# A change to a kernel

A Trainium2 kernel in raw Bass. Each change is traced through the code before it is run; then its result is given, and at the end why.

## The inputs

From the reference program:

~~~python
D_MODEL = 1024
BATCH = 1
SEQ = 512
DEPTH = 1
D_PLE = 256
HEAD_DIM = 64
ROPE_DIM = HEAD_DIM // 4
ROPE_THETA = 500000.0
N_HEADS_A = 8
N_HEADS_B = 8
WIDTH_A = N_HEADS_A * HEAD_DIM
WIDTH_B = N_HEADS_B * HEAD_DIM
N_IDX_HEADS = 8
IDX_DIM = 64
TOPK_MAX = 256
Q_BLOCK = 128
EPS = 1e-6
NEG = -1e30
SPLITS = (WIDTH_A, HEAD_DIM, HEAD_DIM, WIDTH_A,
          N_IDX_HEADS * IDX_DIM, IDX_DIM, N_IDX_HEADS,
          WIDTH_B, WIDTH_B, WIDTH_B, N_HEADS_B, WIDTH_B)
D_IN = sum(SPLITS)
ROPE_THETA_2 = 10000.0
BLOCK = 128
SWA_HEADS = 8
SWA_KV_HEADS = 2
SWA_GROUP = SWA_HEADS // SWA_KV_HEADS
WINDOW = 128
MLA_HEADS = 8
MLA_NOPE_DIM = 64
MLA_ROPE_DIM = 32
MLA_V_DIM = 64
MLA_QK_DIM = MLA_NOPE_DIM + MLA_ROPE_DIM
Q_LORA_RANK = 384
KV_LORA_RANK = 256
D_FF = -(-8 * D_MODEL // (3 * 256)) * 256
IN_WIDTH = int(sum(IN_SIZES))
IN_OFFSETS = [int(v) for v in np.cumsum(IN_SIZES)[:-1]]
_drawn_inputs = setup_inputs
def setup_inputs(seed=0):
    out = dict(first_inputs(seed))
    for name, value in second_inputs(seed + 1).items():
        if name != "x":
            out[name + "_2"] = value
    return out
def setup_inputs(seed=0):
    import zlib
    import numpy as np
    out = dict(_drawn_inputs(seed))
    spreads = {}
    factors = {'g_post': 4.427,
     'g_ple': 4.707,
     'mix_norm_g_2': 8.0,
     'swa_sinks_2': 182.463,
     'q_norm_g_2': 8.0,
     'kv_norm_g_2': 8.0,
     'ffn_norm_g_2': 5.708,
     'final_norm_g_2': 23.931}
    for name, (base, spread) in spreads.items():
        noise = np.random.default_rng([zlib.crc32(name.encode()), seed]).standard_normal(out[name].shape)
        drawn = base * np.exp(spread * noise) if base else spread * noise
        out[name] = __import__('jax').numpy.asarray(drawn.astype(out[name].dtype))
    for name, factor in factors.items():
        out[name] = (out[name] * factor).astype(out[name].dtype)
    return out
~~~

## The kernel

This version passes the check below. Parts that the changes do not touch are left out, as marked.

~~~python
from contextlib import ExitStack
import numpy as np
import concourse.bass as bass
from concourse import mybir
F32 = mybir.dt.float32
F32R = mybir.dt.float32r
BF16 = mybir.dt.bfloat16
ALU = mybir.AluOpType
ACT = mybir.ActivationFunctionType
P = 128
S = 512
NB = S // P
D = 1024
KD = D // P
DH = 64
H = 8
WA = H * DH
TOPK = min(256, S // 4)
EPS = 1e-6
NEG = -1e30
TAKEN = -3e38
D_PLE = 256
QR, KVR, MR = 384, 256, 32
MQK = DH + MR
DFF = 2816
CH = 2048
O_QA, O_KA, O_GA, O_QI, O_KI = 0, 512, 640, 1152, 1664
O_QB, O_KB, O_VB, O_FB, O_GB = 1736, 2248, 2760, 3272, 3280
O2_Q, O2_KV, O2_QL, O2_KVL, O2_GA, O2_GB = 0, 512, 768, 1152, 1440, 2464
SM_W = 208
SM_KI, SM_WI, SM_FB, SM_KA, SM_VA = 0, 64, 72, 80, 144
_C = {}
_at = 0
for _n, _w in (("ident", P), ("cum", 3 * P + S), ("cos1", NB * 8), ("sin1", NB * 8), ("cos2", NB * 32),
               ("sin2", NB * 32), ("cos3", NB * 16), ("sin3", NB * 16), ("band", 2 * P), ("causal", 3 * P + P)):
    _C[_n] = (_at, _w)
    _at += _w
CST_W = _at
GV = {"pre": 0, "post": 8, "ple": 16, "mix": 24, "ffn": 32, "q": 40, "kv": 43}
GV_W = 45
def constants():
    f = np.float32
    c = np.zeros((P, CST_W), f)
    q = np.arange(P)[:, None]
    def put(name, a):
        o, w = _C[name]
        c[:, o:o + w] = a
    put("ident", np.eye(P, dtype=f))
    k = np.arange(4 * P)[None, :] - 3 * P
    put("causal", np.where(k <= q, 0, NEG).astype(f))
    k = np.arange(3 * P + S)[None, :] - 3 * P
    put("cum", np.where(k >= q, 1, 0).astype(f))
    kj = np.arange(2 * P)[None, :]
    diff = q - kj + P
    put("band", np.where((diff >= 0) & (diff < P), 0, NEG).astype(f))
    pos = (np.arange(NB)[None, :, None] * P + np.arange(P)[:, None, None]).astype(f)
    for n, half, freqs in (
        ("1", 8, f(500000.0) ** (-np.arange(8, dtype=f) / f(8))),
        ("2", 32, f(10000.0) ** (-np.arange(0, 64, 2, dtype=f) / f(64))),
        ("3", 16, f(10000.0) ** (-np.arange(0, 32, 2, dtype=f) / f(32))),
    ):
        ang = (pos * freqs.astype(f)[None, None, :]).astype(f)
        put("cos" + n, np.cos(ang).reshape(P, NB * half))
        put("sin" + n, np.sin(ang).reshape(P, NB * half))
    return c
def plan_weights():
    chunks, units = [], {}
    def unit(name, rows, per, pieces):
        first, n = len(chunks), sum(w for _, _, w in pieces)
        sizes = per if isinstance(per, list) else [per] * (rows // P // per)
        k = 0
        for size in sizes:
            off, ps = 0, []
            for arr, col, w in pieces:
                ps.append((arr, k * P, col, w, off))
                off += w
            assert size * n <= CH
            chunks.append((size, n, ps, k))
            k += size
        units[name] = (first, len(sizes), rows // P, n)
    w1, w2 = "w_in", "w_in_2"
    unit("qi", D, [1, 1, 2, 4], [(w1, O_QI, WA)])
    unit("sm", D, 8, [(w1, O_KI, 72), (w1, O_FB, 8), (w1, O_KA, 128)])
    unit("qb", D, 4, [(w1, O_QB, WA)])
    unit("kb", D, 4, [(w1, O_KB, WA)])
    unit("vb", D, 4, [(w1, O_VB, WA)])
    unit("ga", D, 4, [(w1, O_GA, WA)])
    unit("qa", D, 4, [(w1, O_QA, WA)])
    unit("gb", D, 4, [(w1, O_GB, WA)])
    for i in range(4):
        unit(f"m{i}", D, 4, [("w_merge", 512 * i, 512)])
    for i in range(2):
        for n, arr in (("ya", "w_branch_a"), ("yb", "w_branch_b")):
# ... lines 94 to 113 left out
        for n, arr in (("za", "w_o_swa_2"), ("zb", "w_o_mla_2")):
# ... lines 115 to 121 left out
CHUNKS, UNITS = plan_weights()
LAST_OF = {f + n - 1: name for name, (f, n, _, _) in UNITS.items()}
class Attn:
    def __init__(self, name, index, keys):
        self.name, self.index = name, index
        self.units = [(h, b) for h in range(H) for b in range(NB)]
        self.keys = keys
    def queries(self, kb):
        seen = [b for b in range(NB) if self.keys(b)[0] <= kb < self.keys(b)[1]]
        return seen[0], seen[-1] + 1
def causal_keys(b):
    return 0, b + 1
def band_keys(b):
    return max(b - 1, 0), b + 1
ATT = {n: Attn(n, i, k) for i, (n, k) in enumerate((("fox", causal_keys), ("dsa", causal_keys),
                                                    ("swa", band_keys), ("mla", causal_keys)))}
NU = NB * H
SIDE = {"fox": ("ga", "qa"), "dsa": ("m0", "m1"), "swa": ("n0", "n1"), "mla": ("n2", "n3")}
def side_steps(unit, groups):
    first, n, _, _ = UNITS[unit]
    return [(c, j, k) for tiles in groups for c in range(first, first + n) for j in tiles
            for k in range(CHUNKS[c][0])]
SIDE_ALL, SIDE_FROM, SIDE_NEXT = 32, 2, 38
SIDE_FIRST = {"fox": 8, "dsa": 8, "swa": 8, "mla": 16}
SIDE_TAIL = {"fox": (29, 2), "dsa": (29, 2), "swa": (29, 2), "mla": (22, 1)}
SIDE_SPLIT = {"fox": (20, 27), "dsa": (20, 27), "swa": (20, 27), "mla": (12, 19)}
def side_count(name, i):
    first, (start, per) = SIDE_FIRST[name], SIDE_TAIL[name]
    done = first + min(SIDE_ALL - first, max(0, i - SIDE_FROM + 1))
    return done + per * max(0, i - start + 1)
def side_end(name, tile):
    step = 12 + 4 * (tile % 2) + 16 * (tile // 2)
    return next(i for i in range(NU + 9) if side_count(name, i) >= step)
PAIR_HI_AT, PAIR_LO_AT = {1: 1, 5: 2, 13: 3}, {0: 1, 3: 2, 11: 3}
ROUNDS_FIRST, ROUNDS_NEXT = 10, 3
PT_W = NB * (NB + 1)
RING = 5
LAG_R, LAG_T, LAG_HI, LAG_LO, LAG_PV = 2, 4, 4, 5, 8
# ... lines 160 to 162 left out
    def fill(stage, banks):
        use[stage] = []
        for b in banks:
            use[stage].append((b, count[b]))
            count[b] += 1
    four = [0, 1, 2, 3]
    def attention(name):
        a = ATT[name]
        use[name + ".l"], use[name + ".t"], use[name + ".o"] = [], [], []
        for i in range(NU):
            for stage, b in ((".l", (4, 5)[i % 2]), (".t", (6, 7, 3)[i % 3])):
                use[name + stage].append((b, count[b]))
                count[b] += 1
        for h in range(H):
            use[name + ".o"].append((0, count[0]))
            count[0] += 1
        fill(SIDE[name][0], [1, 2, 1, 2])
        fill(SIDE[name][1], [1, 2, 4, 5])
# ... lines 181 to 212 left out
USE = plan_banks()
def build(nc, dram, out):
    ctx = ExitStack()
    with ctx:
        def sb(name, shape, dt=F32):
            return ctx.enter_context(nc.sbuf_tensor(name, shape, dt))
        def sem(name):
            return ctx.enter_context(nc.semaphore(name))
        def place(name, offset, shape, dt=F32):
            with ExitStack() as st:
                if offset:
                    st.enter_context(nc.sbuf_tensor("below_" + name, [P, int(offset * 256)], F32))
                return st.enter_context(nc.sbuf_tensor(name, shape, dt))
# ... lines 226 to 229 left out
        ones = sb("ones", [P, P])
        gv = sb("gv", [P, GV_W])
# ... lines 232 to 239 left out
        qs = sb("qs", [P, 2, H])
        sb("pad", [P, 104])
        w_raw = sb("w_raw", [P, 2, CH])
        w_hi = sb("w_hi", [P, 2, CH], F32R)
        w_lo = sb("w_lo", [P, 2, CH], F32R)
        aH = sb("aH", [P, KD, S], F32R)
        aL = sb("aL", [P, KD, S], F32R)
# ... lines 247 to 250 left out
        xT = place("xT", 0, [P, KD, S])
# ... lines 252 to 258 left out
        sm = place("sm", 94, [P, NB, SM_W])
# ... lines 260 to 314 left out
        NF = DFF // P
# ... lines 316 to 320 left out
        def tab(name):
            o, w = _C[name]
            return cst[:, o - P:o - P + w]
        def rope_tab(name, half):
            return tab(name).rearrange("p (b f) -> p b f", b=NB)
        bank = [ctx.enter_context(nc.psum_tensor(f"bank{i}", [P, S], F32)) for i in range(8)]
        filled = [sem(f"filled{i}") for i in range(8)]
        emptied = [sem(f"emptied{i}") for i in range(8)]
        w_landed = [sem(f"w_landed{i}") for i in range(2)]
        w_hi_ready, w_lo_ready, w_used = sem("w_hi_ready"), sem("w_lo_ready"), sem("w_used")
        x_landed = [sem(f"x_landed{i}") for i in range(4)]
        gains_landed, cst_landed, small_landed, p_landed = sem("gains_landed"), sem("cst_landed"), sem("small_landed"), sem("p_landed")
        ones_ready, half_ready = sem("ones_ready"), sem("half_ready")
        sq_ready, sum_ready, rt_ready = sem("sq_ready"), sem("sum_ready"), sem("rt_ready")
        diag_ready = sem("diag_ready")
        a_hi_ready, a_lo_ready = sem("a_hi_ready"), sem("a_lo_ready")
        roped, kr_copied = sem("roped"), sem("kr_copied")
        logf_ready, cum_stored = sem("logf_ready"), sem("cum_stored")
        cum_landed = [sem(f"cum_landed{i}") for i in range(2)]
        lf_in, lf_ln = sem("lf_in"), sem("lf_ln")
# ... lines 341 to 360 left out
        x_dram = nc.dram_tensor("x_scratch", (P, KD * S), F32, kind="Internal").ap()
        cum_dram = nc.dram_tensor("cum_scratch", (H, S), F32, kind="Internal").ap()
        def pair_hi(part, j):
            return ((tQ, tK)[part][:, :], (qbT, kbT)[part][:, 0, :], (tQ, tK)[part][:, :], (qbT, kbT)[part][:, 1, :])[j].bitcast(F32R)
        def pair_lo(part, j):
            return (qbT, kbT)[part][:, j, :].bitcast(F32R)
        def att_done(name):
            b, n = USE[name + ".o"][H - 1]
            return emptied[b], n + 1
        def wait_filled(eng, stage, i):
            b, n = USE[stage][i]
            eng.wait_ge(filled[b], n + 1)
        def wait_emptied(eng, stage, i):
            b, n = USE[stage][i]
            eng.wait_ge(emptied[b], n + 1)
        def bank_of(stage, i):
            return bank[USE[stage][i][0]]
        def empties(ins, stage, i):
            ins.then_inc(emptied[USE[stage][i][0]], 1)
        def wait_used(eng, c):
            if c in LAST_OF:
                wait_filled(eng, LAST_OF[c], len(USE[LAST_OF[c]]) - 1)
            else:
                eng.wait_ge(w_used, sum(1 for i in range(c + 1) if i not in LAST_OF))
        def p_place(a, h, kb, b):
            if a.keys is band_keys:
                return 2 * NB * (h % 2) + kb + b
            return NB * kb + b if h % 2 == 0 else NB * NB - (NB + 1) * kb + b
        def p_order(a, h, b):
            k0, k1 = a.keys(b)
            return sorted(range(k0, k1), key=lambda kb: p_place(a, h, kb, b))
        def p_views(a, i, pt, part):
            h, b = a.units[i]
            at = [p_place(a, h, kb, b) for kb in p_order(a, h, b)]
            step = at[1] - at[0] if len(at) > 1 else 1
            return pt[:, part, at[0]:at[-1] + 1:step, :]
        def t_view(a, i):
            h, b = a.units[i]
            n = (a.keys(b)[1] - a.keys(b)[0]) * P
            return bank_of(a.name + ".t", i)[:, 0:n].rearrange("p (k q) -> p k q", q=P)
        def w_view(buf, c):
            per, n, _, _ = CHUNKS[c]
            return buf[:, c % 2, 0:per * n].rearrange("p (k n) -> p k n", n=n)
        landed, total = [], [0, 0]
        for c, (_, _, ps, _) in enumerate(CHUNKS):
            total[c % 2] += 16 * len(ps)
            landed.append(total[c % 2])
        block = ctx.enter_context(nc.Block())
        @block.sync
        def _(sp_):
            sp_.dma_start(gv[:], dram["gains"]).then_inc(gains_landed, 16)
            xv = dram["xT"].rearrange("(k p) t -> p k t", p=P)
            def load(c):
                if c >= 2:
                    sp_.wait_ge(w_hi_ready, c - 1)
                    sp_.wait_ge(w_lo_ready, c - 1)
                per, n, ps, _ = CHUNKS[c]
                v = w_view(w_raw, c)
                for arr, r0, c0, w, off in ps:
                    src = dram[arr][0, r0:r0 + per * P, c0:c0 + w].rearrange("(k p) n -> p k n", p=P)
                    sp_.dma_start(v[:, :, off:off + w], src).then_inc(w_landed[c % 2], 16)
            def load_cum(h):
                sp_.dma_start(cB[:, h % 2, :], cum_dram[h:h + 1, :].broadcast_to([P, S])).then_inc(cum_landed[h % 2], 16)
            def stack_head(h):
                sp_.wait_ge(pair_hi_ready, 2 * (h // 2) + 2)
                sp_.wait_ge(pair_lo_ready, 2 * (h // 2) + 2)
                r = slice(DH * (h % 2), DH * (h % 2) + DH)
                hi, lo = ([f(p, h // 2)[r, :] for p in range(2)] for f in (pair_hi, pair_lo))
                for dst, top, bottom in ((fQ[:, h % 2, :], hi[0], lo[0]), (fK[:, h % 2, 0, :], hi[1], hi[1]),
                                         (fK[:, h % 2, 1, :], lo[1], lo[1])):
                    sp_.dma_start(dst[0:DH].bitcast(F32), top.bitcast(F32)).then_inc(head_landed[h % 2], 16)
                    sp_.dma_start(dst[DH:P].bitcast(F32), bottom.bitcast(F32)).then_inc(head_landed[h % 2], 16)
            for i in range(4):
                sp_.dma_start(xT[:, 2 * i:2 * i + 2, :], xv[:, 2 * i:2 * i + 2, :]).then_inc(x_landed[i], 16)
                if i < 2:
                    load(i)
            sp_.dma_start(bfg[:], dram["b_forget"].broadcast_to([P, H])).then_inc(small_landed, 16)
            sp_.dma_start(snk[:, 0, :], dram["swa_sinks_2"].broadcast_to([P, H])).then_inc(small_landed, 16)
            for c in range(2, len(CHUNKS)):
                load(c)
                if c == UNITS["qi"][0] + 2:
                    sp_.dma_start(ident[:], dram["cst"][:, 0:P]).then_inc(cst_landed, 16)
                    sp_.dma_start(cst[:], dram["cst"][:, P:]).then_inc(cst_landed, 16)
                if c == UNITS["vb"][0]:
                    wait_emptied(sp_, "cum", 0)
                    sp_.dma_start(cum_dram, cT[:, :]).then_inc(cum_stored, 16)
                    sp_.wait_ge(cum_stored, 16)
                    for h in range(2):
                        load_cum(h)
                if c == UNITS["ga"][0] + 1:
# ... lines 451 to 457 left out
                if c == UNITS["wo0"][0] + 1:
                    sp_.wait_ge(u_lo_ready, 16)
                    sp_.dma_start(xT[:], xv).then_inc(x_back, 16)
                if c == UNITS["ya0"][0]:
                    sp_.wait_ge(u_lo_ready, 8)
                    sp_.dma_start(pr[:], dram["pT"].rearrange("(k p) t -> p k t", p=P)).then_inc(p_landed, 16)
                if c == UNITS["skv"][0]:
                    sp_.wait_ge(x_new, 16)
                    sp_.dma_start(x_dram, xT[:].rearrange("p k t -> p (k t)")).then_inc(x_stored, 16)
                if c == UNITS["za0"][0]:
                    wait_emptied(sp_, "mla.o", H - 1)
                    sp_.dma_start(xT[:].rearrange("p k t -> p (k t)"), x_dram).then_inc(x_back, 16)
                if c == UNITS["down"][0] + 4:
                    sp_.wait_ge(ff_lo, NF)
                    sp_.dma_start(gfin[:], dram["final_norm_g_2"].broadcast_to([P, D])).then_inc(small_landed, 16)
            for b in range(NB):
                sp_.wait_ge(fin_ready, b + 1)
                sp_.dma_start(out[0, b * P:(b + 1) * P, :], xr[:, b, :]).then_inc(stored, 16)
            sp_.wait_ge(stored, 16 * NB)
        @block.gpsimd
        def _(pool):
            pool.memset(ones[:], 1.0).then_inc(ones_ready, 1)
            next_chunk = [0]
            def lo_through(c_end):
                for c in range(next_chunk[0], min(c_end + 1, len(CHUNKS))):
                    n = CHUNKS[c][0] * CHUNKS[c][1]
                    pool.wait_ge(w_hi_ready, c + 1)
                    pool.tensor_tensor(out=w_lo[:, c % 2, 0:n], in0=w_raw[:, c % 2, 0:n],
                                       in1=w_hi[:, c % 2, 0:n].bitcast(F32), op=ALU.subtract).then_inc(w_lo_ready, 1)
                    next_chunk[0] = c + 1
            for u, t in (("qb", qbT), ("kb", kbT)):
                lo_through(UNITS[u][0] + UNITS[u][1] + 1)
                wait_emptied(pool, "norm1", 1)
                for j in range(NB):
                    wait_emptied(pool, u, j)
                    pool.tensor_tensor(out=t[:, j, :], in0=t[:, j, :], in1=rB[:], op=ALU.mult).then_inc(qb_scaled, 1)
            def lo_quarter(c, q):
                n = CHUNKS[c][0] * CHUNKS[c][1] // 4
                at = slice(q * n, q * n + n)
                if q == 0:
                    pool.wait_ge(w_hi_ready, c + 1)
                ins = pool.tensor_tensor(out=w_lo[:, c % 2, at], in0=w_raw[:, c % 2, at],
                                         in1=w_hi[:, c % 2, at].bitcast(F32), op=ALU.subtract)
                if q == 3:
                    ins.then_inc(w_lo_ready, 1)
                    next_chunk[0] = c + 1
            def scale_rows(name, sc_):
                a = ATT[name]
                for i in range(NU):
                    h, b = a.units[i]
                    n = (a.keys(b)[1] - a.keys(b)[0]) * P
                    pool.wait_ge(row_inv, a.index * NU + i + 1)
                    s = sc_[:, i % RING, 0:n]
                    pool.tensor_scalar(s, s, rsum[:, i:i + 1], 1.0, ALU.mult, ALU.mult).then_inc(scaled, 1)
                    if name == "fox" and i in PAIR_LO_AT:
                        split_pair(PAIR_LO_AT[i])
# ... lines 514 to 516 left out
                    if name == "mla" and b == NB - 2 and h + 2 < H:
                        pool.wait_ge(scaled, a.index * NU + i + 1)
                        split_head(h + 2)
            def split_pair(j):
                for p, t in enumerate((qbT, kbT)):
                    pool.wait_ge(pair_hi_ready, 2 * j + p + 1)
                    pool.tensor_tensor(out=pair_lo(p, j), in0=t[:, j, :], in1=pair_hi(p, j).bitcast(F32),
                                       op=ALU.subtract).then_inc(pair_lo_ready, 1)
            def split_head(h):
                for p, (t, m_) in enumerate(((mqT, mQ), (mkT, mK))):
                    pool.wait_ge(mla_hi_ready, 2 * h + p + 1)
                    pool.tensor_tensor(out=m_[0:MQK, h % 2, 1, :], in0=t[0:MQK, h, :],
                                       in1=m_[0:MQK, h % 2, 0, :].bitcast(F32), op=ALU.subtract).then_inc(mla_lo_ready, 1)
                pool.wait_ge(mla_lo_ready, 2 * h + 2)
            lo_through(UNITS["ga"][0])
            pool.wait_ge(qb_scaled, 8)
            split_pair(0)
            lo_through(UNITS["ga"][0] + 1)
# ... lines 535 to 537 left out
            lo_through(UNITS["n0"][0] + 1)
            scale_rows("swa", sc2)
            lo_through(UNITS["n2"][0] + 1)
            for h in range(2):
                split_head(h)
            scale_rows("mla", sc2)
            lo_through(len(CHUNKS) - 1)
        @block.scalar
        def _(act):
            nxt = [0]
            def hi_through(c_end):
                for c in range(nxt[0], min(c_end + 1, len(CHUNKS))):
                    n = CHUNKS[c][0] * CHUNKS[c][1]
                    act.wait_ge(w_landed[c % 2], landed[c])
                    if c >= 2:
                        wait_used(act, c - 2)
                    act.activation(w_hi[:, c % 2, 0:n], w_raw[:, c % 2, 0:n], ACT.Copy).then_inc(w_hi_ready, 1)
                    nxt[0] = c + 1
            def ahead(unit):
                first, n, _, _ = UNITS[unit]
                hi_through(first + n)
            def evac(stage, i, dst, src=None, scale=1.0):
                wait_filled(act, stage, i)
                src = bank_of(stage, i)[:] if src is None else src
                empties(act.activation(dst, src, ACT.Copy, scale=scale), stage, i)
            def square(n, j, src):
                base = 8 * (n - 1)
                if base + j >= 2:
                    act.wait_ge(sum_ready, base + j - 1)
                act.activation(sq[:, j % 2, :], src, ACT.Square).then_inc(sq_ready, 1)
            def rms(n):
                wait_filled(act, f"norm{n}", 0)
                empties(act.activation(rT[:], bank_of(f"norm{n}", 0)[:, 0:NB], ACT.Sqrt, scale=1.0 / D, bias=EPS),
                        f"norm{n}", 0)
            def hi_half(c, q):
                n = CHUNKS[c][0] * CHUNKS[c][1] // 2
                at = slice(q * n, q * n + n)
                if q == 0:
                    act.wait_ge(w_landed[c % 2], landed[c])
                    wait_used(act, c - 2)
                ins = act.activation(w_hi[:, c % 2, at], w_raw[:, c % 2, at], ACT.Copy)
                if q == 1:
                    ins.then_inc(w_hi_ready, 1)
                    nxt[0] = c + 1
            def silu(g, j):
                wait_emptied(act, ("ga", "gb")[g], j)
                t = (gA, gB)[g][:, j, :]
                act.activation(t, t, ACT.Silu).then_inc(gate_ready, 1)
            def gate_sigmoid(block, q):
                wait_emptied(act, ("m", "n")[block - 1] + str(q // NB), q % NB)
                t = (gates1, gates2)[block - 1][q]
                act.activation(t, t, ACT.Sigmoid).then_inc(sg_ready, 1)
            def exps(name, sc_, pt, att):
                a = ATT[name]
                scale = MQK ** -0.5 if name == "mla" else DH ** -0.5
                for i in range(NU + LAG_PV + 1):
# ... lines 594 to 598 left out
                    if LAG_HI <= i < NU + LAG_HI:
# ... lines 600 to 602 left out
                        wait_filled(act, name + ".t", u)
                        act.activation(p_views(a, u, pt, 0), t_view(a, u), ACT.Copy).then_inc(p_hi, 1)
                    if 0 <= i < NU:
                        h, b = a.units[i]
# ... lines 607 to 622 left out
                        hi_half(UNITS[SIDE[name][1]][0] + 2, i - SIDE_NEXT)
            def split_high(tm_, st, n_roped):
                act.wait_ge(roped, n_roped)
                for b in range(NB):
                    act.activation(st[:, b, :, 0:DH], tm_[:, b, :].rearrange("p (h d) -> p h d", h=H),
                                   ACT.Copy).then_inc(split_hi, 1)
            def twice_high(dst, src):
                for c in range(2):
                    act.activation(dst[:, :, c * DH:(c + 1) * DH], src, ACT.Copy).then_inc(split_hi, 1)
            act.wait_ge(gains_landed, 16)
            for j in range(KD):
                act.wait_ge(x_landed[j // 2], 16)
                act.activation(aH[:, j, :], xT[:, j, :], ACT.Copy, scale=gv[:, GV["pre"] + j:GV["pre"] + j + 1]).then_inc(a_hi_ready, 1)
                square(1, j, xT[:, j, :])
                if j % 2 == 1 or j == 0:
                    hi_through((j + 1) // 2)
            hi_through(UNITS["sm"][0])
            rms(1)
            act.wait_ge(rt_ready, 1)
            ahead("qi")
            for b in range(NB):
                evac("qi", b, tmI[:, b, :], scale=rT[:, b:b + 1])
            ahead("sm")
            for b in range(NB):
                evac("sm", b, sm[:, b, :], src=bank_of("sm", b)[:, 0:SM_W], scale=rT[:, b:b + 1])
# ... lines 648 to 673 left out
            for b in range(NB):
                wait_filled(act, "vb", b)
                act.activation(vbS[:, 0, b, :], bank_of("vb", b)[:], ACT.Copy, scale=rT[:, b:b + 1]).then_inc(split_hi, 1)
            hi_through(UNITS["ga"][0] + 1)
            exps("fox", sp, pT, attB)
# ... lines 679 to 702 left out
            def sums_high(base, y, z_hi, next_y, next_w):
                for t in range(KD):
                    if t == 3:
                        hi_through(UNITS[next_y][0])
                    if t == 4:
                        hi_through(UNITS[next_w][0])
                    act.wait_ge(z_ready, base + t + 1)
                    act.activation(z_hi[t], y[:, t, :], ACT.Copy).then_inc(u_hi_ready, 1)
# ... lines 711 to 847 left out
        def _(dve):
            steps, ropes = [0], [0]
            def link(ins):
                steps[0] += 1
                ins.then_inc(dve_step, 1)
                dve.wait_ge(dve_step, steps[0])
            def mult(o, a, b):
                return dve.tensor_tensor(out=o, in0=a, in1=b, op=ALU.mult)
            def add_sq(n, j):
                base = 8 * (n - 1)
                dve.wait_ge(sq_ready, base + j + 1)
                if j == 0:
                    if n > 1:
                        wait_filled(dve, f"norm{n - 1}", 0)
                    dve.tensor_copy(ssum[:], sq[:, 0, :]).then_inc(sum_ready, 1)
                else:
                    dve.wait_ge(sum_ready, base + j)
                    dve.tensor_tensor(out=ssum[:], in0=ssum[:], in1=sq[:, j % 2, :], op=ALU.add).then_inc(sum_ready, 1)
            def rms(n):
                wait_emptied(dve, f"norm{n}", 0)
                dve.reciprocal(rT[:], rT[:]).then_inc(rt_ready, 1)
                dve.wait_ge(rt_ready, n)
                for b in range(NB):
                    ins = dve.tensor_scalar(rB[:, b * P:(b + 1) * P], ident[:], rT[:, b:b + 1], None, ALU.mult)
                ins.then_inc(diag_ready, 1)
                wait_filled(dve, f"norm{n}", 1)
                empties(dve.tensor_copy(rB[:], bank_of(f"norm{n}", 1)[:]), f"norm{n}", 1)
                wait_emptied(dve, f"norm{n}", 1)
            def rope(x, shape, half, cos, sin, t0, t1):
                x1, x2 = x[..., 0:half], x[..., half:2 * half]
                mult(t0, x2, sin)
                mult(t1, x1, sin)
                mult(x1, x1, cos)
                link(mult(x2, x2, cos))
                dve.tensor_tensor(out=x1, in0=x1, in1=t0, op=ALU.subtract)
                dve.tensor_tensor(out=x2, in0=x2, in1=t1, op=ALU.add).then_inc(roped, 1)
                ropes[0] += 1
                dve.wait_ge(roped, ropes[0])
            def rope_blocks(x, heads, half, which, rp):
                cos, sin = (rope_tab(n + which, half).rearrange("p b (o f) -> p b o f", o=1)
                            .broadcast_to([P, NB, heads, half]) for n in ("cos", "sin"))
                n = NB * heads * half
                t0, t1 = (rp[:, i, 0:n].rearrange("p (b h f) -> p b h f", b=NB, h=heads) for i in range(2))
                rope(x, None, half, cos, sin, t0, t1)
            def rope_block(x, b, heads, half, which, rp):
                cos, sin = (rope_tab(n + which, half)[:, b:b + 1, :].broadcast_to([P, heads, half])
                            for n in ("cos", "sin"))
                n = heads * half
                t0, t1 = (rp[:, i, 0:n].rearrange("p (h f) -> p h f", h=heads) for i in range(2))
                rope(x, None, half, cos, sin, t0, t1)
            def evac(stage, i, dst, src=None):
                wait_filled(dve, stage, i)
                empties(dve.tensor_copy(dst, bank_of(stage, i)[:] if src is None else src), stage, i)
            def softmax(name, sc_, pt, k_bias):
                a = ATT[name]
                scale = MQK ** -0.5 if name == "mla" else DH ** -0.5
                for i in range(NU + LAG_LO):
# ... lines 905 to 940 left out
                    for j in range(NB):
                        if i == side_end(name, j) + 1:
                            gate_tile(SIDE[name][0], j, {"fox": gA[:, j, :], "dsa": gates1[j], "swa": gates2[j],
                                                         "mla": gates2[2 * NB + j]}[name])
            def gate_tile(unit, j, dst):
                wait_filled(dve, unit, j)
                empties(mult(dst, bank_of(unit, j)[:], rB[:]), unit, j)
            def split_pair(j):
                if j:
                    for h in range(2):
                        dve.wait_ge(head_landed[h], 96 * (2 if j == 3 else 1))
                for p, t in enumerate((qbT, kbT)):
                    dve.tensor_copy(pair_hi(p, j), t[:, j, :]).then_inc(pair_hi_ready, 1)
            def split_head(h):
                if h >= 2:
                    wait_filled(dve, "mla.l", NB * (h - 1) - 1)
                for t, m_ in ((mqT, mQ), (mkT, mK)):
                    dve.tensor_copy(m_[0:MQK, h % 2, 0, :], t[0:MQK, h, :]).then_inc(mla_hi_ready, 1)
            splits = [0]
            def split_low(tm_, st):
                for b in range(NB):
                    splits[0] += 1
                    dve.wait_ge(split_hi, splits[0])
                    dve.tensor_tensor(out=st[:, b, :, DH:P], in0=tm_[:, b, :].rearrange("p (h d) -> p h d", h=H),
                                      in1=st[:, b, :, 0:DH].bitcast(F32), op=ALU.subtract).then_inc(split_lo, 1)
            def twice_low(dst, hi, src):
                splits[0] += 2
                dve.wait_ge(split_hi, splits[0])
                for c in range(2):
                    dve.tensor_tensor(out=dst[:, :, c * DH:(c + 1) * DH], in0=src,
                                      in1=hi[:, :, c * DH:(c + 1) * DH].bitcast(F32), op=ALU.subtract).then_inc(split_lo, 1)
            def blend(base, names, y, part, z_hi, z_lo, gates):
                def low(t):
                    dve.wait_ge(u_hi_ready, 2 * base + 8 + t + 1)
                    dve.tensor_tensor(out=z_lo[t], in0=y[:, t, :], in1=z_hi[t].bitcast(F32),
                                      op=ALU.subtract).then_inc(u_lo_ready, 1)
                for half in range(2):
                    a, b = (f"{n}{half}" for n in names)
# ... lines 979 to 986 left out
                        wait_filled(dve, b, j)
                        empties(mult(part[:, t % 2, :], bank_of(b, j)[:], gates[8 + t]), b, j)
                        wait_emptied(dve, b, j)
                        dve.tensor_tensor(out=y[:, t, :], in0=y[:, t, :], in1=part[:, t % 2, :],
                                          op=ALU.add).then_inc(z_ready, 1)
                        if j >= 1:
                            low(t - 1)
                    low(NB * half + NB - 1)
            dve.wait_ge(gains_landed, 16)
            for j in range(KD):
                dve.wait_ge(a_hi_ready, j + 1)
                dve.scalar_tensor_tensor(out=aL[:, j, :], in0=xT[:, j, :], scalar=gv[:, GV["pre"] + j:GV["pre"] + j + 1],
                                         in1=aH[:, j, :].bitcast(F32), op0=ALU.mult, op1=ALU.subtract).then_inc(a_lo_ready, 1)
                add_sq(1, j)
            rms(1)
            dve.wait_ge(cst_landed, 32)
            dve.tensor_copy(ident16[:], ident[:])
            dve.tensor_copy(diag16[:], tab("causal")[:, 3 * P:4 * P]).then_inc(half_ready, 1)
            dve.wait_ge(small_landed, 32)
            tm4 = tmI[:, :, :].rearrange("p b (h d) -> p b h d", h=H)
            for b in range(NB):
                wait_emptied(dve, "qi", b)
            rope_blocks(tm4, H, 8, "1", rp)
            for b in range(NB):
                wait_emptied(dve, "sm", b)
            z = lf[:, 0, :].rearrange("p (b h) -> p b h", b=NB)
            link(dve.tensor_tensor(out=z, in0=sm[:, :, SM_FB:SM_FB + H],
# ... lines 1014 to 1029 left out
            dve.wait_ge(lf_ln, 1)
            dve.tensor_tensor(out=lf[:, 3, :], in0=lf[:, 2, :], in1=lf[:, 1, :], op=ALU.subtract).then_inc(logf_ready, 1)
            span = {1: (0, 2 * P), 2: (2 * P, 5 * P), 3: (5 * P, 9 * P)}
            for i in range(24):
# ... lines 1034 to 1052 left out
            def top_rounds(n):
                for r in range(n):
                    for b in range(1, NB):
                        lo, hi = span[b]
                        ins = dve.max(out=m8[:, b - 1, :], in_=sc[:, lo:hi])
                    link(ins)
                    for b in range(1, NB):
                        lo, hi = span[b]
                        ins = dve.match_replace(out=sc[:, lo:hi], in_to_replace=m8[:, b - 1, :], in_values=sc[:, lo:hi],
                                                imm_value=TAKEN)
                    link(ins)
# ... lines 1064 to 1072 left out
            def fox_bias(h, b):
                if b == 0:
                    dve.wait_ge(cum_landed[h % 2], 16 * (h // 2 + 1))
                return cB[:, h % 2, 0:(b + 1) * P]
# ... lines 1077 to 1110 left out
            def residual(n, gname, after, gnext):
                for j in range(9):
                    if j < 8:
                        g = gv[:, GV[gname] + j:GV[gname] + j + 1]
                        link(dve.scalar_tensor_tensor(out=tmp[:, j % 2, :], in0=oT[:, j, :], scalar=g, in1=rB[:],
                                                      op0=ALU.mult, op1=ALU.mult))
                        dve.tensor_tensor(out=xT[:, j, :], in0=xT[:, j, :], in1=tmp[:, j % 2, :],
                                          op=ALU.add).then_inc(x_new, 1)
                    if j >= 1:
                        low_x(n, j - 1, gnext)
                        if after:
                            add_sq(after, j - 1)
            def low_x(n, j, gnext):
                dve.wait_ge(a_hi_ready, 8 * n + j + 1)
                g = 1.0 if gnext is None else gv[:, GV[gnext] + j:GV[gnext] + j + 1]
                dve.scalar_tensor_tensor(out=aL[:, j, :], in0=xT[:, j, :], scalar=g, in1=aH[:, j, :].bitcast(F32),
                                         op0=ALU.mult, op1=ALU.subtract).then_inc(a_lo_ready, 1)
# ... lines 1128 to 1261 left out
        def _(pe):
            def open_bank(stage, i):
                b, n = USE[stage][i]
                if n:
                    pe.wait_ge(emptied[b], n)
                return bank[b]
            def fills(ins, stage, i):
                ins.then_inc(filled[USE[stage][i][0]], 1)
            def gemm(unit, in_hi, in_lo, token_major, in_ready=None, between=None, k_first=0, by_rows=False):
                first, n_chunks, _, _ = UNITS[unit]
                for c in range(first, first + n_chunks):
                    if c != first + n_chunks - 1 or by_rows:
                        for k in range(CHUNKS[c][0]):
                            if between and CHUNKS[c][3] + k == UNITS[unit][2] - 1:
                                between()
                            for j in range(4):
                                part(unit, c, j, in_hi, in_lo, token_major, in_ready, k_first, k, k + 1)
                    else:
                        for j in range(4):
                            part(unit, c, j, in_hi, in_lo, token_major, in_ready, k_first, 0, CHUNKS[c][0])
# ... lines 1282 to 1313 left out
            def norm(n):
                pe.wait_ge(sum_ready, 8 * n)
                o = open_bank(f"norm{n}", 0)
                for b in range(NB):
                    ins = pe.matmul(o[:, b:b + 1], ssum[:, b * P:(b + 1) * P], ones[:, 0:1], start=True, stop=True)
                fills(ins, f"norm{n}", 0)
            def spread(n):
                pe.wait_ge(diag_ready, n)
                o = open_bank(f"norm{n}", 1)
                fills(pe.matmul(o[:], ones[:], rB[:], start=True, stop=True), f"norm{n}", 1)
            def turn_tile(stage, i, src, rows=P):
                o = open_bank(stage, i)
                for b in range(NB):
                    ins = pe.transpose(o[0:rows, b * P:(b + 1) * P], src(b), ident[:])
                fills(ins, stage, i)
            def side(name, at, to):
                units = SIDE[name]
                steps = [(u, *s) for u, groups in zip(units, (((0, 1), (2, 3)), (range(NB),))) for s in side_steps(u, groups)]
                for u, c, j, k in steps[at:to]:
                    part(u, c, j, aH, aL, u == "qa", None, 0, k, k + 1)
# ... lines 1334 to 1383 left out
            def stacked(q, k):
                return lambda h, qs_, ks_: ((q(h)[:, qs_], k(h, 0)[:, ks_]), (q(h)[:, qs_], k(h, 1)[:, ks_]))
            def a_ready(n):
                def wait(kk):
                    pe.wait_ge(a_hi_ready, 8 * n + kk + 1)
                    pe.wait_ge(a_lo_ready, 8 * n + kk + 1)
                return wait
            def u_from(stage, n):
                def wait(kk):
                    if stage:
                        wait_emptied(pe, stage, n + kk)
                    else:
                        pe.wait_ge(u_lo_ready, n + kk + 1)
                return wait
            pe.wait_ge(ones_ready, 1)
            gemm("qi", aH, aL, True, a_ready(0), lambda: norm(1), by_rows=True)
            spread(1)
            gemm("sm", aH, aL, True)
            gemm("qb", aH, aL, False)
            pe.wait_ge(cst_landed, 32)
            pe.wait_ge(half_ready, 1)
            pe.wait_ge(split_lo, NB)
            for j in range(H):
                turn_tile("t.qi", j, lambda b: spI[:, b, j, :].bitcast(F32))
            pe.wait_ge(split_lo, NB + 2)
            for j in range(2):
                turn_tile("t.ki", j, lambda b: kdI[:, j, b, :].bitcast(F32))
            for j in range(H):
                wait_emptied(pe, "t.qi", j)
            for j in range(2):
                wait_emptied(pe, "t.ki", j)
# ... lines 1415 to 1488 left out
            def turn_mq(i):
                pe.wait_ge(roped, 6 + 2 * NB + i)
                for j in range(4):
                    turn_tile(f"t.mq{i}", j, lambda b: uq[i][:, b, j * MQK:(j + 1) * MQK], rows=MQK)
            def turn_mk(i):
                pe.wait_ge(kr_copied, 2)
                pe.wait_ge(mk_ready, 4 * i + 4)
                for j in range(4):
                    turn_tile(f"t.mk{i}", j, lambda b: mk[i][:, b, j, :], rows=MQK)
# ... lines 1498 to 1511 left out
            def mla_scores(h, qs_, ks_):
                q, k = mQ[0:MQK, h % 2], mK[0:MQK, h % 2]
                return ((q[:, 0, qs_], k[:, 0, ks_]), (q[:, 0, qs_], k[:, 1, ks_]), (q[:, 1, qs_], k[:, 0, ks_]))
# ... lines 1515 to 1551 left out
NAMES = ["w_in", "w_branch_a", "w_branch_b", "w_merge", "w_out", "w_ple", "w_ple_gate", "b_forget",
         "w_in_2", "swa_sinks_2", "w_uq_2", "w_ukv_2", "w_o_swa_2", "w_o_mla_2", "w_out_2", "w_gate_2",
         "w_up_2", "w_down_2"]
def kernel(**inputs):
# ... lines 1556 to 1566 left out
    dram = {n: nc.dram_tensor(f"in_{n}", a.shape, mybir.dt.from_np(a.dtype), kind="ExternalInput").ap()
            for n, a in arrays.items()}
    out = nc.dram_tensor("out_x", (1, S, D), F32, kind="ExternalOutput").ap()
# ... lines 1570 to 1573 left out
~~~

## The check

Each version is built for the chip and then run in the instruction-level simulator with its race detector on. The run must end, and the outputs must be finite and agree with the reference within bounds. A version can fail by a data race, a semaphore race, a deadlock, NaN or inf, wrong values, a read of memory that it has not written, or a refusal by the build. The simulator fills memory that was never written with NaN and refuses most reads of bytes that still belong to an earlier tile.

## Change 1, to the kernel above

~~~diff
--- before.py
+++ after.py
@@ -38,6 +38,11 @@
 CST_W = _at
 GV = {"pre": 0, "post": 8, "ple": 16, "mix": 24, "ffn": 32, "q": 40, "kv": 43}
 GV_W = 45
+X_PIECES = ((0, 1), (1, 2), (2, 4), (4, 6), (6, 8))
+W_PIECES = ((0, 1), (1, 2), (2, 4), (4, 6), (6, 8))
+WARM = 10
+def piece_of(pieces, k):
+    return next(n for n, (a, b) in enumerate(pieces) if a <= k < b)
 def constants():
     f = np.float32
     c = np.zeros((P, CST_W), f)
@@ -79,7 +84,7 @@
             k += size
         units[name] = (first, len(sizes), rows // P, n)
     w1, w2 = "w_in", "w_in_2"
-    unit("qi", D, [1, 1, 2, 4], [(w1, O_QI, WA)])
+    unit("qi", D, 4, [(w1, O_QI, WA)])
     unit("sm", D, 8, [(w1, O_KI, 72), (w1, O_FB, 8), (w1, O_KA, 128)])
     unit("qb", D, 4, [(w1, O_QB, WA)])
     unit("kb", D, 4, [(w1, O_KB, WA)])
@@ -328,7 +333,9 @@
         emptied = [sem(f"emptied{i}") for i in range(8)]
         w_landed = [sem(f"w_landed{i}") for i in range(2)]
         w_hi_ready, w_lo_ready, w_used = sem("w_hi_ready"), sem("w_lo_ready"), sem("w_used")
-        x_landed = [sem(f"x_landed{i}") for i in range(4)]
+        x_landed = [sem(f"x_landed{i}") for i in range(len(X_PIECES))]
+        qi_landed = [sem(f"qi_landed{i}") for i in range(len(W_PIECES))]
+        qi_hi, qi_lo = sem("qi_hi"), sem("qi_lo")
         gains_landed, cst_landed, small_landed, p_landed = sem("gains_landed"), sem("cst_landed"), sem("small_landed"), sem("p_landed")
         ones_ready, half_ready = sem("ones_ready"), sem("half_ready")
         sq_ready, sum_ready, rt_ready = sem("sq_ready"), sem("sum_ready"), sem("rt_ready")
@@ -398,12 +405,23 @@
             h, b = a.units[i]
             n = (a.keys(b)[1] - a.keys(b)[0]) * P
             return bank_of(a.name + ".t", i)[:, 0:n].rearrange("p (k q) -> p k q", q=P)
+        def qi_step(buf, k):
+            return buf[:, k // 4, 512 * (k % 4):512 * (k % 4) + 512]
+        def qi_ready(eng, part_, k):
+            steps_ready, chunks_ready = ((qi_hi, w_hi_ready), (qi_lo, w_lo_ready))[part_]
+            if k % 4 == 3:
+                eng.wait_ge(chunks_ready, k // 4 + 1)
+            else:
+                eng.wait_ge(steps_ready, 3 * (k // 4) + k % 4 + 1)
+        def qi_done(ins, part_, k):
+            steps_ready, chunks_ready = ((qi_hi, w_hi_ready), (qi_lo, w_lo_ready))[part_]
+            ins.then_inc(chunks_ready if k % 4 == 3 else steps_ready, 1)
         def w_view(buf, c):
             per, n, _, _ = CHUNKS[c]
             return buf[:, c % 2, 0:per * n].rearrange("p (k n) -> p k n", n=n)
         landed, total = [], [0, 0]
         for c, (_, _, ps, _) in enumerate(CHUNKS):
-            total[c % 2] += 16 * len(ps)
+            total[c % 2] += 16 * len(ps) if c >= 2 else 0
             landed.append(total[c % 2])
         block = ctx.enter_context(nc.Block())
         @block.sync
@@ -430,15 +448,19 @@
                                          (fK[:, h % 2, 1, :], lo[1], lo[1])):
                     sp_.dma_start(dst[0:DH].bitcast(F32), top.bitcast(F32)).then_inc(head_landed[h % 2], 16)
                     sp_.dma_start(dst[DH:P].bitcast(F32), bottom.bitcast(F32)).then_inc(head_landed[h % 2], 16)
-            for i in range(4):
-                sp_.dma_start(xT[:, 2 * i:2 * i + 2, :], xv[:, 2 * i:2 * i + 2, :]).then_inc(x_landed[i], 16)
-                if i < 2:
-                    load(i)
+            arr, _, c0, w, _ = CHUNKS[0][2][0]
+            for i in range(len(X_PIECES)):
+                a, b = X_PIECES[i]
+                sp_.dma_start(xT[:, a:b, :], xv[:, a:b, :]).then_inc(x_landed[i], 16)
+                a, b = W_PIECES[i]
+                src = dram[arr][0, a * P:b * P, c0:c0 + w].rearrange("(k p) n -> p k n", p=P)
+                dst = w_raw[:, a // 4, 512 * (a % 4):512 * (a % 4) + 512 * (b - a)]
+                sp_.dma_start(dst.rearrange("p (k n) -> p k n", n=w), src).then_inc(qi_landed[i], 16)
             sp_.dma_start(bfg[:], dram["b_forget"].broadcast_to([P, H])).then_inc(small_landed, 16)
             sp_.dma_start(snk[:, 0, :], dram["swa_sinks_2"].broadcast_to([P, H])).then_inc(small_landed, 16)
             for c in range(2, len(CHUNKS)):
                 load(c)
-                if c == UNITS["qi"][0] + 2:
+                if c == UNITS["sm"][0]:
                     sp_.dma_start(ident[:], dram["cst"][:, 0:P]).then_inc(cst_landed, 16)
                     sp_.dma_start(cst[:], dram["cst"][:, P:]).then_inc(cst_landed, 16)
                 if c == UNITS["vb"][0]:
@@ -477,7 +499,7 @@
         @block.gpsimd
         def _(pool):
             pool.memset(ones[:], 1.0).then_inc(ones_ready, 1)
-            next_chunk = [0]
+            next_chunk = [2]
             def lo_through(c_end):
                 for c in range(next_chunk[0], min(c_end + 1, len(CHUNKS))):
                     n = CHUNKS[c][0] * CHUNKS[c][1]
@@ -544,7 +566,7 @@
             lo_through(len(CHUNKS) - 1)
         @block.scalar
         def _(act):
-            nxt = [0]
+            nxt = [2]
             def hi_through(c_end):
                 for c in range(nxt[0], min(c_end + 1, len(CHUNKS))):
                     n = CHUNKS[c][0] * CHUNKS[c][1]
@@ -629,13 +651,17 @@
             def twice_high(dst, src):
                 for c in range(2):
                     act.activation(dst[:, :, c * DH:(c + 1) * DH], src, ACT.Copy).then_inc(split_hi, 1)
+            act.wait_ge(ones_ready, 1)
+            act.activation(qs[:, 0, 0:1], ones[:, 0:1], ACT.Square)
             act.wait_ge(gains_landed, 16)
-            for j in range(KD):
-                act.wait_ge(x_landed[j // 2], 16)
-                act.activation(aH[:, j, :], xT[:, j, :], ACT.Copy, scale=gv[:, GV["pre"] + j:GV["pre"] + j + 1]).then_inc(a_hi_ready, 1)
-                square(1, j, xT[:, j, :])
-                if j % 2 == 1 or j == 0:
-                    hi_through((j + 1) // 2)
+            for j in range(KD + 1):
+                if j < KD:
+                    act.wait_ge(x_landed[piece_of(X_PIECES, j)], 16)
+                    act.activation(aH[:, j, :], xT[:, j, :], ACT.Copy, scale=gv[:, GV["pre"] + j:GV["pre"] + j + 1]).then_inc(a_hi_ready, 1)
+                    act.wait_ge(qi_landed[piece_of(W_PIECES, j)], 16)
+                    qi_done(act.activation(qi_step(w_hi, j), qi_step(w_raw, j), ACT.Copy), 0, j)
+                if j >= 1:
+                    square(1, j - 1, xT[:, j - 1, :])
             hi_through(UNITS["sm"][0])
             rms(1)
             act.wait_ge(rt_ready, 1)
@@ -993,13 +1019,18 @@
                             low(t - 1)
                     low(NB * half + NB - 1)
             dve.wait_ge(gains_landed, 16)
-            for j in range(KD):
-                dve.wait_ge(a_hi_ready, j + 1)
-                dve.scalar_tensor_tensor(out=aL[:, j, :], in0=xT[:, j, :], scalar=gv[:, GV["pre"] + j:GV["pre"] + j + 1],
-                                         in1=aH[:, j, :].bitcast(F32), op0=ALU.mult, op1=ALU.subtract).then_inc(a_lo_ready, 1)
-                add_sq(1, j)
+            for j in range(KD + 1):
+                if j < KD:
+                    dve.wait_ge(a_hi_ready, j + 1)
+                    dve.scalar_tensor_tensor(out=aL[:, j, :], in0=xT[:, j, :], scalar=gv[:, GV["pre"] + j:GV["pre"] + j + 1],
+                                             in1=aH[:, j, :].bitcast(F32), op0=ALU.mult, op1=ALU.subtract).then_inc(a_lo_ready, 1)
+                    qi_ready(dve, 0, j)
+                    qi_done(dve.tensor_tensor(out=qi_step(w_lo, j), in0=qi_step(w_raw, j), in1=qi_step(w_hi, j).bitcast(F32),
+                                              op=ALU.subtract), 1, j)
+                if j >= 1:
+                    add_sq(1, j - 1)
+            dve.wait_ge(cst_landed, 32)
             rms(1)
-            dve.wait_ge(cst_landed, 32)
             dve.tensor_copy(ident16[:], ident[:])
             dve.tensor_copy(diag16[:], tab("causal")[:, 3 * P:4 * P]).then_inc(half_ready, 1)
             dve.wait_ge(small_landed, 32)
@@ -1396,7 +1427,29 @@
                         pe.wait_ge(u_lo_ready, n + kk + 1)
                 return wait
             pe.wait_ge(ones_ready, 1)
-            gemm("qi", aH, aL, True, a_ready(0), lambda: norm(1), by_rows=True)
+            for _ in range(WARM):
+                pe.matmul(bank[7][:, 0:P], ones[:], ones[:], start=True, stop=True)
+            for k in range(KD):
+                if k == KD - 1:
+                    norm(1)
+                for m in range(3):
+                    if m == 0:
+                        pe.wait_ge(a_hi_ready, k + 1)
+                        qi_ready(pe, 0, k)
+                    elif m == 1:
+                        pe.wait_ge(a_lo_ready, k + 1)
+                    else:
+                        qi_ready(pe, 1, k)
+                    for j in range(NB):
+                        if k == 0 and m == 0:
+                            open_bank("qi", j)
+                        tok = slice(j * P, (j + 1) * P)
+                        ins = pe.matmul(bank_of("qi", j)[:], (aH, aL, aH)[m][:, k, tok], qi_step((w_hi, w_hi, w_lo)[m], k),
+                                        start=(k == 0 and m == 0), stop=(k == KD - 1 and m == 2), skip_group_check=True)
+                        if k == KD - 1 and m == 2:
+                            fills(ins, "qi", j)
+                        elif k == 3 and m == 2 and j == NB - 1:
+                            ins.then_inc(w_used, 1)
             spread(1)
             gemm("sm", aH, aL, True)
             gemm("qb", aH, aL, False)
~~~

### Trace

1. Hunks in the diff's order.
 - Constants `X_PIECES`, `W_PIECES`, `WARM`, and `piece_of`.
 - Unit `qi` becomes two chunks of four rows instead of [1,1,2,4], so every later chunk number drops by two.
 - Semaphores: five `x_landed`, five `qi_landed`, plus `qi_hi` and `qi_lo`.
 - Helpers `qi_step`, `qi_ready`, `qi_done`; `landed` no longer counts chunks 0 and 1.
 - SP: five x pieces interleaved with five `w_raw` pieces; the constant load moves to `c == UNITS["sm"][0]`.
 - Pool and ACT counters start at chunk 2.
 - ACT: a dummy Square into `qs`, then a loop of nine trips that writes `aH`, `w_hi` and `sq`.
 - DVE: the same loop shape, now also writing `w_lo`; `cst_landed` is waited before `rms(1)`.
 - PE: ten warm matmuls into bank 7, then the qi product written out by hand.

2. Chunk numbers. `qi` is chunks 0 and 1, `sm` is 2, `qb` starts at 3. `LAST_OF` holds 1 and 2; chunk 0 is not in it. `wait_used(act, 0)` therefore asks `w_used >= 1`, which `elif k == 3 and m == 2 and j == NB - 1: ins.then_inc(w_used, 1)` supplies. `wait_used(act, 1)` asks for the fill of qi index 3, made at k=7, m=2, j=3. Later non-last chunks count from 2 upward, matching the single increment given here.

3. Do the DMA pieces land where `qi_step` reads? Piece (0,1) fills slot 0 elements 0..511; (1,2) fills 512..1023; (2,4) fills 1024..2047; (4,6) fills slot 1 0..1023; (6,8) fills 1024..2047. `qi_step(buf, 5)` is slot 1, 512..1023, inside piece 3, and `piece_of(W_PIECES, 5)` is 3. Each piece has its own semaphore waited to 16. The tuple `arr, _, c0, w, _` matches `(arr, k * P, col, w, off)`, and the size 512 fits both sides.

4. `landed`: the conditional covers the whole added value. Chunk 2 has three pieces, so `landed[2]` is 48 on `w_landed[0]`; the qi pieces no longer increment it. The count agrees.

5. Step semaphores. `qi_hi` reaches 1, 2, 3 at k=0,1,2 and 4, 5, 6 at k=4,5,6; the wait value `3 * (k // 4) + k % 4 + 1` gives the same. At k=3 and 7, `w_hi_ready` becomes 1 and 2, with ACT its only incrementer. ACT is strict FIFO, so the increment at k=3 covers the earlier three rows. `qi_lo` is likewise incremented by DVE alone.

6. Could the loops block each other? ACT trip j does aH j, hi j, then `square(1, j-1)`, which waits `sum_ready >= j-2`; DVE supplies that through `add_sq(1, j-3)` in its trip j-2. DVE trip j needs `a_hi_ready` j+1 and the hi of row j, both issued by ACT before that square. At j=8 ACT does square 7, waiting 6, given in DVE trip 6. PE's `norm(1)` waits `sum_ready >= 8`, which does not depend on PE. SP's `load(2)` needs `w_hi_ready` 1 and `w_lo_ready` 1, both from row 3. DVE's moved `cst_landed` wait needs only SP past `load(2)`. No cycle appears, and `rms(1)` now reads `ident` after its wait.

7. Warm matmuls: `ones` is waited for by `ones_ready`. They write bank 7 columns 0..127, unread. Whichever stage takes bank 7 next is also opened by PE, and the Trainium skill's TensorE page states that MATMULs start and complete in program order; a reader waits on that later fill. `plan_banks` is partly left out, so the stage's name is unseen, but any first reader waits on a PE fill. In the qi product every bank opens with start at k=0, m=0, and `norm(1)` uses its own bank. The dummy Square reads the memset `ones` and writes one element of `qs` early; its uses lie in unseen lines far behind.

8. `w_lo_ready` now has two incrementers. DVE gives `ins.then_inc(chunks_ready ...)` at rows 3 and 7; Pool starts with `next_chunk = [2]` and gives `.then_inc(w_lo_ready, 1)` for chunk 2 onward. Intended values are 1 and 2 from DVE, 3 from Pool. Is Pool's first increment ordered after DVE's second?

9. Pool's chunk 2 subtract waits only `w_hi_ready >= 3`. ACT makes that third increment in `hi_through(UNITS["sm"][0])`, before `rms(1)`. Its conditions are: `w_landed[0] >= 48`, from `load(2)`, needing `w_hi_ready` 1 and `w_lo_ready` 1; `w_used >= 1`, from PE at k=3, needing the lo of row 3; and ACT's own order, whose last link to DVE is square 7's wait `sum_ready >= 6`. The sixth `sum_ready` is `add_sq(1, 5)`, DVE trip 6. DVE's row 7 subtract is in trip 7, after that. Nothing printed requires it before ACT's chunk 2 copy. `rms(1)` would order it, through `norm(1)` and `sum_ready` 8, but comes afterwards.

10. Consequence. With `w_lo_ready` at 1, Pool's chunk 2 increment can make it 2 while row 7 of `w_lo` is unwritten. One wait for 2 is open to this: SP's `load(3)`, which then overwrites `w_raw` slot 1 while DVE may still read it. That wait can be met by the increment of DVE or of Pool. On likely timing DVE is much earlier: the chunk 2 load moves about 850 KB and is then copied and subtracted over 1664 columns. Values would likely come out right, yet order rests on speed alone.

11. Is another line closing it? Pool's earlier work is the `ones` memset. `wait_emptied(pool, "norm1", 1)` comes only after `lo_through` of the qb chunks. Chunk 2's Pool write to `w_lo` slot 0 itself is safe, by `w_used` 1. The gap in step 9 stands.

12. Weighing. Indices, counts, banks and progress hold. The fault is the shared count `w_lo_ready`, incremented by DVE and Pool without order around value 2; a detector working from ordering should report a semaphore race before values are compared. The forecast is C; the remaining doubt is whether the detector judges by ordering or by the run's observed sequence, in which case it passes.

Verdict before the run: it fails with a semaphore race (chance of passing: 33 in 100).

### Result

The version failed with a semaphore race.

~~~text
SemaphoreRace: Pool (I-480) increments semaphore 119:w_lo_ready from 2 to 3 and is not ordered after SP (I-74)'s wait for it >= 2, which can be met by DVE (I-2811) (incremented it to 2) and also by this update: on hardware the wait may pass after either.
~~~

## Trying a fix

Step 9 found this gap: Pool's chunk 2 update takes `w_lo_ready` from 2 to 3, unordered after DVE's row 7 update, which takes it to 2 and which SP's `load(3)` wait counts. Here Pool is to wait for 2 before `lo_through` starts.

~~~diff
--- before.py
+++ after.py
@@ -500,4 +500,5 @@
         def _(pool):
             pool.memset(ones[:], 1.0).then_inc(ones_ready, 1)
+            pool.wait_ge(w_lo_ready, 2)
             next_chunk = [2]
             def lo_through(c_end):
~~~

Only DVE can now supply counts 1 and 2, and every Pool increment follows its wait for both, so the waits of SP and PE for 2 have one source. DVE's rows need from Pool only the `ones` memset, issued before the new wait, so no cycle appears. No count or buffer changes. The remaining risk is a fault that the early stop hid, perhaps around bank 7 or `qs` in left-out lines; it weighs little. Chance of passing: 89 in 100.

The patched version passed the check.

The pass confirms that Pool's wait for 2 removes the reported race and that no other fault stood behind it in this check; the patched version was not run on a chip. It cures the fault. It gives up an overlap: chunk 2's subtract can no longer begin before DVE's row 7 update, although only its increment had to follow.

## Why change 1 failed

A wait for a count is safe from an increment that could stand in for one it counted only where that increment is ordered after the wait or after those it counted. Before the change, by the printed lines, Pool alone incremented `w_lo_ready`. A chip has the same hole: engines share no order but semaphores (the architecture page of the Trainium skill), so `load(3)` could overwrite `w_raw` slot 1 under DVE's read; not run.

The trace in hindsight. The forecast was right. Steps 8 to 10 decided it, and for SP's wait they hold: square 7 waits for 0 + 7 - 1 = 6, and chunk 2 is 8 x 208 = 1664 columns, 851968 bytes, as step 10 has it.

Step 7 rests on the left-out `plan_banks` for bank 7's next user and on unseen lines for `qs`; the patched version passing shows that the check found nothing there. Step 12's doubt is settled: the detector reported although Pool's update was seen going from 2 to 3, so it judges by order. The message names SP's wait alone; PE's wait for 2 at row 7 is not exposed in the same way, as it comes after `norm(1)`, which waits `sum_ready >= 8`.

To carry over. When part of a counting semaphore's increments moves to another engine, check each wait on it: every increment of either engine that could stand in for one that the wait counts must be ordered after that wait, or after the increments that it counts. Otherwise the wait can be met by the wrong producer.
